# A change to a kernel

A Trainium2 kernel in raw Bass. Each change is traced through the code before it is run; then its result is given, and at the end why.

## The inputs

From the reference program:

~~~python
D_MODEL = 1024
BATCH = 1
SEQ = 2048
DEPTH = 1
DN_HEADS = 4
DN_HEAD_DIM = 128
DN_WIDTH = DN_HEADS * DN_HEAD_DIM
DN_CONV = 5
DN_CHUNK = 64
N_DIR = 2
SWA_Q_HEADS = 8
SWA_KV_HEADS = 2
SWA_HEAD_DIM = 64
SWA_WIDTH = SWA_Q_HEADS * SWA_HEAD_DIM
SWA_KV_WIDTH = SWA_KV_HEADS * SWA_HEAD_DIM
WINDOW = 128
BLOCK = 128
ROPE_THETA = 10000.0
EPS = 1e-6
MIX_WIDTH = DN_WIDTH + SWA_WIDTH
SPLITS = (DN_WIDTH, DN_WIDTH, DN_WIDTH, DN_WIDTH, N_DIR * DN_HEADS, N_DIR * DN_HEADS,
          SWA_WIDTH, SWA_KV_WIDTH, SWA_KV_WIDTH, SWA_WIDTH)
IN_WIDTH = 4 * DN_WIDTH + 2 * N_DIR * DN_HEADS + 2 * SWA_WIDTH + 2 * SWA_KV_WIDTH
CHUNK = 64
N_LEFT_CHUNKS = 8
BAND = (N_LEFT_CHUNKS + 1) * CHUNK
ATT_HEADS = 8
ATT_HEAD_DIM = 64
D_ATT = ATT_HEADS * ATT_HEAD_DIM
D_CONV = D_MODEL // 2
CONV_WIDTH = 3
MAX_REL = 128
N_REL = 2 * MAX_REL + 1
NEG_BIG = -1e30
IN_SIZES = (D_ATT, D_ATT, D_ATT, D_ATT, D_CONV, D_CONV, D_CONV, D_CONV, D_MODEL, D_MODEL)
IN_COLS = sum(IN_SIZES)
def setup_inputs(seed=0):
    out = dict(first_inputs(seed))
    for name, value in second_inputs(seed + 1).items():
        if name != "x":
            out[name + "_2"] = value
    return out
def setup_inputs(seed=0):
    import zlib
    import numpy as np
    out = dict(_drawn_inputs(seed))
    spreads = {}
    factors = {'norm_w': 3.812,
     'dn_out_norm_w': 19.309,
     'swa_q_norm_w': 8.0,
     'swa_k_norm_w': 8.0,
     'swa_sinks': 8.0,
     'rel_bias_2': 64.0,
     'conv_b_2': 64.0,
     'norm_g_2': 8.0,
     'w_att_out_2': 5.694}
    for name, (base, spread) in spreads.items():
        noise = np.random.default_rng([zlib.crc32(name.encode()), seed]).standard_normal(out[name].shape)
        drawn = base * np.exp(spread * noise) if base else spread * noise
        out[name] = __import__('jax').numpy.asarray(drawn.astype(out[name].dtype))
    for name, factor in factors.items():
        out[name] = (out[name] * factor).astype(out[name].dtype)
    return out
~~~

## The kernel

This version passes the check below. Parts that the changes do not touch are left out, as marked.

~~~python
from contextlib import ExitStack
import numpy as np
import concourse.bass as bass
from concourse import mybir
F32 = mybir.dt.float32
F32R = mybir.dt.float32r
I32 = mybir.dt.int32
ALU = mybir.AluOpType
ACT = mybir.ActivationFunctionType
AX_X = mybir.AxisListType.X
P = 128
SEQ = 2048
TILES = SEQ // P
# ... lines 14 to 16 left out
NCOL = 512
GROUPS = SEQ // NCOL
# ... lines 19 to 29 left out
HD = 64
C_ID, C_TRIF, C_TRIB, C_ONES, C_MINF, C_MINB, C_MAXF, C_MAXB = range(8)
C_BAND = 8
N_CONST = 11
LEVELS = (1, 2, 4, 8, 16, 32, 64)
HUGE = 3e38
START = 1
# ... lines 37 to 57 left out
    def sem(self, name):
        self.used.append(self.nc.alloc_semaphore(f"{self.name}_{name}"))
        engines = (self.nc.gpsimd, self.nc.scalar, self.nc.vector, self.nc.tensor, self.nc.gpsimd)
        engines[len(self.used) % len(engines)].sem_inc(self.used[-1], START)
        return self.used[-1]
    def sems(self, name, n):
        return [self.sem(f"{name}{i}") for i in range(n)]
# ... lines 65 to 69 left out
        mm = nc.tensor.matmul(out, al, bh, start=False, stop=(last and i == n - 1))
# ... lines 71 to 88 left out
        at = slice(g * NCOL, (g + 1) * NCOL)
        mm = split_products(nc, out[:, at], [(whi[:, k, :], wlo[:, k, :], hi[:, k, at], lo[:, k, at])
                                             for k in range(KT)])
    return mm
def norm_project(nc, x, norm_row, consts, w_tiles, conv_w, hi, lo, out):
    PAD = DN_TAPS // 2
    LAST = DN_TILES - 1
    PAIRS = TILES // 2
    with Ctx(nc, "np", USED) as c:
        S = range(2)
        raw, whi, wlo = weight_tiles(c)
        wrow = c.sb("wrow", [P, DM])
        ident = c.sb("ident", [P, P])
# ... lines 102 to 110 left out
        const_in = c.sem("const_in")
# ... lines 112 to 117 left out
        turned = c.sems("turned", 2)
# ... lines 119 to 137 left out
        cols = [slice(g * NCOL, (g + 1) * NCOL) for g in range(GROUPS)]
# ... lines 139 to 294 left out
        def _(pe):
            def turn(p):
                for e, t, s, at in rows_of(p):
                    pe.wait_ge(xs_ready[s], t // 4 + 1 + START)
                    pe.wait_ge(h_lo[e], p + START)
                    for k in range(KT):
                        part = slice(k * P, (k + 1) * P)
                        mm = nc.tensor.transpose(pt[e][:, part], xb[s][:, part], ident[:])
                    mm.then_inc(turned[e], 1)
# ... lines 304 to 336 left out
def rows_prepare(nc, w_groups, hi, lo, rows, consts, qkv, pack):
    WR = ROW_GROUP
# ... lines 339 to 342 left out
    with Ctx(nc, "rp", USED) as c:
        S = range(2)
# ... lines 345 to 347 left out
        ob = [c.sb(f"ob{s}", [P, WR]) for s in S]
        ident = c.sb("ident", [P, P])
# ... lines 350 to 361 left out
        const_in = c.sem("const_in")
# ... lines 363 to 390 left out
        def _(sp):
# ... lines 392 to 414 left out
            def store_rows(u):
# ... lines 416 to 418 left out
                sp.dma_start(rows[t, :, g * WR:(g + 1) * WR], ob[s][:]).then_inc(rows_stored[s], 16)
            load_fm(0)
            sp.dma_start(ident[:], consts[:, C_ID * P:(C_ID + 1) * P]).then_inc(const_in, 16)
# ... lines 422 to 424 left out
            sp.dma_start(tri[:], consts[:, C_TRIF * P:(C_TRIB + 1) * P].rearrange("p (a b) -> p a b", a=2)).then_inc(
# ... lines 426 to 506 left out
        def _(act):
            def split_hi(n):
                s = n % 2
                act.wait_ge(w_in[s], 16 * (n // 2) + 16 + START)
                nc.scalar.copy(whi[:, pieces(n % 4), :], raw[s][:]).then_inc(hi_ready[s], 1)
            def front(v):
# ... lines 513 to 516 left out
                nc.scalar.copy(out[v % 2][:, 2, :], v_p[:, 0:2, :].rearrange("p h t -> p (h t)")).then_inc(v_copied, 1)
# ... lines 518 to 520 left out
            def evict(u):
# ... lines 522 to 524 left out
                nc.scalar.copy(ob[s][:], pp[s][:, 0:WR]).then_inc(copied[s], 1)
# ... lines 526 to 531 left out
            for v in range(HALVES):
# ... lines 533 to 545 left out
                nc.scalar.copy(out[s][:, 3:5, :], fm_p[:].rearrange("p (a h) t -> p a (h t)", a=2)).then_inc(fm_copied, 1)
                act.wait_ge(gram_done, v + 1 + START)
                nc.scalar.copy(out[s][:, 6, :], kk_p[:, 0:2, :].rearrange("p h t -> p (h t)")).then_inc(kk_copied, 1)
            evict(UNITS - 1)
        @block.vector
        def _(dve):
# ... lines 552 to 556 left out
            def front(v):
# ... lines 558 to 570 left out
                for dst, frm in ((out[s][:, 1, :], 2), (q_tok[:], 0)):
                    ins = nc.vector.tensor_tensor(dst.rearrange("p (h t) -> p h t", h=2), qk_p[s][:, frm:frm + 2, :],
                                                  norm[:, 2, frm:frm + 2].unsqueeze(2).to_broadcast([P, 2, P]), ALU.mult)
                ins.then_inc(normed[s], 1)
# ... lines 575 to 580 left out
            for v in range(HALVES):
# ... lines 582 to 589 left out
                for d in S:
                    ins = nc.vector.tensor_tensor(out[s][:, 5 * (1 - d), :].rearrange("p (h t) -> p h t", h=2),
                                                  kq_p[:, 0:2, :],
                                                  tri[:, d, :].unsqueeze(1).to_broadcast([P, 2, P]), ALU.mult)
                ins.then_inc(kq_masked, 1)
GA, GB = 2, 4
G_CUM, G_NBETA = range(GA)
G_BETA, G_EREST, G_NBETAE, G_ETOT = range(GB)
def gate_rows_decays(nc, w_group, hi, lo, out, consts, rows, dt_bias, a_log, gates):
    WIDTH = 512
    N = TILES * GATES
    with Ctx(nc, "pg", USED) as c:
# ... lines 602 to 604 left out
        ob = [c.sb(f"ob{s}", [P, WIDTH]) for s in range(2)]
# ... lines 606 to 619 left out
        pk = c.sb("pk", [P, 2, TILES, GA + GB, 4])
# ... lines 621 to 651 left out
        def _(sp):
            def store(t):
                sp.wait_ge(copied[t % 2], t // 2 + 1 + START)
                sp.dma_start(out[t], ob[t % 2][:]).then_inc(stored[t % 2], 16)
            for a, ks in enumerate(pieces):
                sp.dma_start(raw[:, ks, :], w_group[:, ks, :]).then_inc(w_in[a], 16)
            sp.dma_start(logits[:], rows[:, :, BETA_AT:BETA_AT + 2 * GATES].rearrange("t p c -> p t c")).then_inc(
                loaded, 16)
            sp.dma_start(tri[:, 0:2, :], consts[:, C_TRIF * P:(C_TRIB + 1) * P].rearrange(
                "p (a b) -> p a b", a=2)).then_inc(loaded, 16)
            sp.dma_start(tri[:, 2, :], consts[:, C_ONES * P:(C_ONES + 1) * P]).then_inc(loaded, 16)
# ... lines 663 to 668 left out
            for d in range(2):
                sp.dma_start(gates[d].rearrange("t p k -> p t k"), pk[:, d].rearrange("p t k h -> p t (k h)")).then_inc(
# ... lines 671 to 675 left out
        def _(act):
            def evict(t):
# ... lines 678 to 680 left out
                nc.scalar.activation(ob[s][:], pp[s][:], ACT.Silu).then_inc(copied[s], 1)
            for a, ks in enumerate(pieces):
                act.wait_ge(w_in[a], 16 + START)
                nc.scalar.copy(whi[:, ks, :], raw[:, ks, :]).then_inc(hi_ready[a], 1)
# ... lines 685 to 696 left out
            for d in range(2):
                at = slice(4 * d, 4 * d + 4)
                nc.scalar.activation(pk[:, d, :, GA + G_EREST, :], rest[:, :, at], ACT.Exp).then_inc(act_packed, 1)
                nc.scalar.activation(pk[:, d, :, GA + G_ETOT, :],
                                     sums[:, 1, 0:N].rearrange("p (t g) -> p t g", g=GATES)[:, :, at],
                                     ACT.Exp).then_inc(act_packed, 1)
                nc.scalar.copy(pk[:, d, :, G_CUM, :], cum[:, :, at]).then_inc(act_packed, 1)
# ... lines 704 to 706 left out
        def _(dve):
# ... lines 708 to 737 left out
            for d in range(2):
                at = slice(4 * d, 4 * d + 4)
                nc.vector.tensor_copy(pk[:, d, :, GA + G_BETA, :], beta[:, :, at]).then_inc(dve_packed, 1)
                nc.vector.tensor_scalar(pk[:, d, :, G_NBETA, :], beta[:, :, at], -1.0, None, ALU.mult).then_inc(
                    dve_packed, 1)
                nc.vector.scalar_tensor_tensor(out=pk[:, d, :, GA + G_NBETAE, :], in0=beta[:, :, at], scalar=-1.0,
# ... lines 744 to 763 left out
def delta_scan(nc, consts, z_masks, t1_masks, pack, gates, o):
    W = DN_W
    NL = len(LEVELS) - 2
    HP = P // 2
    QP = P // 4
    D = range(2)
    B = range(2)
    at_half = [slice(g * HP, (g + 1) * HP) for g in B]
    cols = [slice(h * P, (h + 1) * P) for h in range(4)]
    with Ctx(nc, "ds", USED) as c:
        ident = c.sb("ident", [P, P])
        idc = c.sb("idc", [P, HP])
        zmask = c.sb("zmask", [P, 2 * NL, QP], I32)
        tmask = c.sb("tmask", [P, 2, QP], I32)
        kk = [c.sb(f"kk{d}", [P, W]) for d in D]
        ga = [c.sb(f"ga{d}", [P, GA, 4]) for d in D]
        pk = [[c.sb(f"pk{d}{b}", [P, 2, 5, W // 2]) for b in B] for d in D]
        gb = [[c.sb(f"gb{d}{b}", [P, GB, 4]) for b in B] for d in D]
        dec = [c.sb(f"dec{d}", [P, 4, P]) for d in D]
        erow = [[c.sb(f"erow{d}{b}", [P, W]) for b in B] for d in D]
        neg_m = [[c.sb(f"neg_m{d}{b}", [P, 4, P]) for b in B] for d in D]
        a_t = [[c.sb(f"a_t{d}{b}", [P, 4, P]) for b in B] for d in D]
        kdec = [[c.sb(f"kdec{d}{b}", [P, 4, P]) for b in B] for d in D]
        qg = [[c.sb(f"qg{d}{b}", [P, 4, P]) for b in B] for d in D]
        vb = [c.sb(f"vb{d}", [P, 4, P]) for d in D]
        t1 = [c.sb(f"t1{d}", [P, 4, HP]) for d in D]
        u = [[c.sb(f"u{d}{b}", [P, 4, HP]) for b in B] for d in D]
        tt = [c.sb(f"tt{d}", [P, 4, HP]) for d in D]
        z = [c.sb(f"z{d}", [P, NL, 4, QP]) for d in D]
        yx = [c.sb(f"yx{d}", [P, 4, HP]) for d in D]
        uf = [c.sb(f"uf{d}", [P, 4, P]) for d in D]
        vd = [c.sb(f"vd{d}", [P, 4, P]) for d in D]
        vnew = [c.sb(f"vnew{d}", [P, 4, P]) for d in D]
# ... lines 797 to 806 stand in the diff
        decay_done = c.sems("decay_done", 2)
        mk_done = c.sems("mk_done", 2)
        m_done = c.sems("m_done", 2)
        t1_done = c.sems("t1_done", 2)
        u1_done = c.sems("u1_done", 2)
# ... lines 812 to 814 left out
        u_copied = c.sems("u_copied", 2)
        tt_done = c.sems("tt_done", 2)
        t_turned = c.sems("t_turned", 2)
        t_copied = c.sems("t_copied", 2)
# ... lines 819 to 822 left out
        uf_copied = c.sems("uf_copied", 2)
        v_gated = c.sems("v_gated", 2)
        gated = c.sems("gated", 2)
        a_ready = c.sems("a_ready", 2)
        ks_done = c.sems("ks_done", 2)
        vd_done = c.sems("vd_done", 2)
        vnew_done = c.sems("vnew_done", 2)
        vnew_copied = c.sems("vnew_copied", 2)
        o_done = c.sems("o_done", 2)
        o_copied = c.sems("o_copied", 2)
        kv_done = c.sems("kv_done", 2)
# ... lines 834 to 840 stand in the diff
            return ap.rearrange("p (h t) -> p h t", h=4)
        def pairs(ap):
            return ap.rearrange("p (c e) t -> p c e t", c=2)
        def packed_heads(d, b, name):
            return pk[d][b][:, :, part(d, name), :].rearrange("p c (e t) -> p c e t", e=2)
# ... lines 846 to 855 left out
                step(i // 2, i % 2, min(3, TILES - 1 - i))
        @block.sync
        def _(sp):
            def load_early(i, d):
                sp.dma_start(kk[d][:].rearrange("p (c w) -> p c w", c=2), pack[tile_of(d, i), :, :, 6, :].rearrange(
# ... lines 861 to 884 stand in the diff
                sp.dma_start(idc[at_half[g], :], consts[at_half[g], C_ID * P + g * HP:C_ID * P + (g + 1) * HP]).then_inc(
                    const_in, 16)
# ... lines 887 to 897 stand in the diff
                load_early(2, d)
            steps(step)
            for d in D:
# ... lines 901 to 912 stand in the diff
                pool.wait_ge(erow_done[d], i + 1 + START)
# ... lines 914 to 920 stand in the diff
                                        ALU.mult).then_inc(a_ready[d], 1)
            def step(j, b, more):
                i = 2 * j + b
                if more:
                    for d in D:
                        intra(i + 1, j + b, 1 - b, d)
# ... lines 927 to 952 stand in the diff
                                        ALU.mult).then_inc(m_done[d], 1)
            def first_level(i, b, d):
                dve.wait_ge(m_done[d], i + 1 + START)
                for g in B:
                    rows = at_half[g]
                    ins = nc.vector.copy_predicated(half(t1[d][rows], 1, d)[:, :, :, 0],
                                                    tmask[rows, d, :].unsqueeze(1).to_broadcast([HP, 4, QP]),
                                                    half(neg_m[d][b][rows, :, at_half[g]], 1, d)[:, :, :, 0])
                ins.then_inc(t1_done[d], 1)
            def first_turn(k, b, d):
                dve.wait_ge(t1_done[d], k + 1 + START)
                nc.vector.transpose(u[d][b][:], t1[d][:]).then_inc(u1_done[d], 1)
            def turn(k, b, n, d):
                dve.wait_ge(u_copied[d], k * NL + n + START)
                nc.vector.transpose(tt[d][:], u[d][b][:]).then_inc(tt_done[d], 1)
            def fill(k, n, d):
                dve.wait_ge(y_done[d], k * NL + n + 1 + START)
# ... lines 970 to 981 stand in the diff
            def state_term(i, b, d):
                dve.wait_ge(ks_done[d], i + 1 + START)
                dve.wait_ge(v_gated[d], i + 1 + START)
                dve.wait_ge(vnew_done[d], i + START)
                for h in range(4):
                    ins = nc.vector.scalar_tensor_tensor(
                        out=vd[d][:, h, :], in0=ps[d][:, 2, cols[h]], scalar=gb[d][b][:, G_NBETAE, h:h + 1],
                        in1=vb[d][:, h, :], op0=ALU.mult, op1=ALU.add)
                ins.then_inc(vd_done[d], 1)
            def next_state(i, b, d):
                dve.wait_ge(kv_done[d], i + 1 + START)
                for h in range(4):
                    ins = nc.vector.scalar_tensor_tensor(out=state[d][:, h, :], in0=state[d][:, h, :],
                                                         scalar=gb[d][b][:, G_ETOT, h:h + 1],
                                                         in1=ps[d][:, 2, cols[h]], op0=ALU.mult, op1=ALU.add)
# ... lines 997 to 1031 stand in the diff
                                          half(id4, LEVELS[n + 1], 1 - d)).then_inc(preset, 1)
# ... lines 1033 to 1039 stand in the diff
                for d in D:
                    if n > 0:
                        turn(0, 0, n, d)
# ... lines 1043 to 1051 stand in the diff
        @block.scalar
        def _(act):
            def differences(i, d, pair):
                act.wait_ge(row_done[d], i + 1 + START)
                if pair == 0:
                    act.wait_ge(m_done[d], i + START)
                    act.wait_ge(a_ready[d], i + START)
                for h in (2 * pair, 2 * pair + 1):
                    ins = nc.scalar.activation(dec[d][:, h, :], ps[d][:, 3, cols[h]], ACT.Abs, scale=-1.0,
                                               bias=ga[d][:, G_CUM, h:h + 1])
                if pair:
                    ins.then_inc(diff_done[d], 1)
            def decays(i, d):
                act.wait_ge(diff_done[d], i + 1 + START)
                nc.scalar.activation(dec[d][:], dec[d][:], ACT.Exp, scale=-1.0).then_inc(decay_done[d], 1)
            def row_exponent(i, b, d):
                nc.scalar.activation(erow[d][b][:], ps[d][:, 3, :], ACT.Exp).then_inc(erow_done[d], 1)
# ... lines 1069 to 1075 stand in the diff
                nc.scalar.copy(half(u[d][b][:], LEVELS[n + 1], 1 - d),
                               packed(ps[d][:, 0, 4 * QP:8 * QP], LEVELS[n + 1])).then_inc(u_copied[d], 1)
            def copy_x(k, d):
# ... lines 1079 to 1084 stand in the diff
                nc.scalar.copy(vnew[d][:], heads(ps[d][:, 2, :])).then_inc(vnew_copied[d], 1)
# ... lines 1086 to 1130 stand in the diff
            rows_of(0, 0)
            for n in range(NL):
                for d in D:
                    copy_u(0, 0, n, d)
                if n == 1:
                    rows_of(1, 1)
# ... lines 1137 to 1142 left out
        def _(pe):
            def row(i, d):
                pe.wait_ge(early_in[d], 32 * i + 32 + START)
                for h in range(4):
                    mm = nc.tensor.transpose(ps[d][:, 3, cols[h]], ga[d][:, G_CUM, h:h + 1].to_broadcast([P, P]),
                                             ident[:])
                mm.then_inc(row_done[d], 1)
            def level_y(k, b, n, d):
# ... lines 1151 to 1153 left out
                else:
                    pe.wait_ge(u_copied[d], k * NL + n + START)
                for h in range(4):
                    for g in B:
                        rows = at_half[g]
                        mm = nc.tensor.matmul(ps[d][rows, 0, h * QP:(h + 1) * QP], neg_m[d][b][rows, h, rows],
                                              half(u[d][b][rows], LEVELS[n + 1], 1 - d)[:, h], start=True, stop=True)
                mm.then_inc(y_done[d], 1)
            def level_u(k, n, d):
                pe.wait_ge(z_done[d], k * NL + n + 1 + START)
                if n > 0:
                    pe.wait_ge(tt_done[d], k * (NL - 1) + n + START)
                for h in range(4):
                    for g in B:
                        rows = at_half[g]
                        mm = nc.tensor.matmul(ps[d][rows, 0, (4 + h) * QP:(5 + h) * QP], (tt if n else t1)[d][rows, h, :],
                                              z[d][rows, n, h, :], start=True, stop=True)
                mm.then_inc(u_done[d], 1)
# ... lines 1172 to 1177 stand in the diff
                        mm = nc.tensor.matmul(ps[d][near, 0, h * HP:(h + 1) * HP], neg_m[d][b][far, h, near],
                                              u[d][b][far, h, :], start=True, stop=True)
                        if h == 3:
                            mm.then_inc(yx_done[d], 1)
# ... lines 1182 to 1188 stand in the diff
            def last_x(k):
                for d in D:
                    pe.wait_ge(yx_copied[d], k + 1 + START)
                    pe.wait_ge(t_copied[d], k + 1 + START)
                for h in range(4):
                    for d in D:
                        near = at_half[d]
                        mm = nc.tensor.matmul(ps[d][near, 0, (4 + h) * HP:(5 + h) * HP], tt[d][near, h, :],
                                              yx[d][near, h, :], start=True, stop=True)
# ... lines 1198 to 1204 stand in the diff
                                          state[d][:, h, :], start=True, stop=True)
                mm.then_inc(ks_done[d], 1)
            def new_values(i, d):
                pe.wait_ge(uf_copied[d], i + 1 + START)
                pe.wait_ge(x_copied[d], i + 1 + START)
                pe.wait_ge(vd_done[d], i + 1 + START)
                for h in range(4):
                    mm = nc.tensor.matmul(ps[d][:, 2, cols[h]], uf[d][:, h, :], vd[d][:, h, :], start=True, stop=True)
                mm.then_inc(vnew_done[d], 1)
            def key_values(i, b, d):
                pe.wait_ge(gated[d], 2 * i + 2 + START)
                pe.wait_ge(vnew_copied[d], i + 1 + START)
                for h in range(4):
# ... lines 1218 to 1267 stand in the diff
            for n in range(NL):
                for d in D:
                    level_y(0, 0, n, d)
                if n == 1:
                    for d in D:
                        pe.wait_ge(erow_done[d], 1 + START)
                        row(1, d)
# ... lines 1275 to 1279 left out
def gates_rope(nc, w_tiles, hi, lo, gate_out, consts, rows, norm_row, cos, sin, out):
    NH = 10
    W = NH * HD
    HH = HD // 2
    KINDS = ((0, 8), (8, 10))
    UNITS = 4 * GROUPS
    PAIRS = TILES // 2
    with Ctx(nc, "gr", USED) as c:
        S = range(2)
# ... lines 1289 to 1291 left out
        ob = [c.sb(f"ob{s}", [P, NCOL]) for s in S]
        ident = c.sb("ident", [P, P])
# ... lines 1294 to 1306 left out
        const_in = c.sem("const_in")
# ... lines 1308 to 1326 left out
        turned = c.sems("turned", 2)
# ... lines 1328 to 1332 left out
        def _(sp):
            def load_x(t):
# ... lines 1335 to 1337 left out
                sp.dma_start(x[t % 4][:], rows[t, :, SWQ_AT:SWQ_AT + W].rearrange("p (h d) -> p h d", h=NH)).then_inc(
# ... lines 1339 to 1349 left out
            def store(u):
                s = u % 2
                sp.wait_ge(copied[s], u // 2 + 1 + START)
                sp.dma_start(gate_out[u // 4, :, (u % 4) * NCOL:(u % 4 + 1) * NCOL], ob[s][:]).then_inc(stored[s], 16)
# ... lines 1354 to 1363 left out
            sp.dma_start(ident[:], consts[:, C_ID * P:(C_ID + 1) * P]).then_inc(const_in, 16)
# ... lines 1365 to 1384 left out
        def _(pool):
            def table(p):
# ... lines 1387 to 1390 left out
                for a, b in ((0, HH), (HH, 0)):
                    for k in range(2):
                        ins = nc.gpsimd.tensor_tensor(sw[s][:, :, k, a:a + HH], tab[s][:, 1, :, a:a + HH],
                                                      wrow[:, k, b:b + HH].unsqueeze(1).to_broadcast([P, 2, HH]),
                                                      ALU.mult)
                ins.then_inc(sin_ready[s], 1)
            def crossed(t):
# ... lines 1398 to 1400 left out
                for a, b in ((0, HH), (HH, 0)):
                    for k, (h0, h1) in enumerate(KINDS):
                        ins = nc.gpsimd.tensor_tensor(
                            xr[s][:, h0:h1, a:a + HH], x[t % 4][:, h0:h1, b:b + HH],
                            sw[t // 2 % 2][:, s, k, a:a + HH].unsqueeze(1).to_broadcast([P, h1 - h0, HH]), ALU.mult)
                ins.then_inc(sined[s], 1)
# ... lines 1407 to 1413 left out
        def _(dve):
# ... lines 1415 to 1418 left out
            def table(p):
                s = p % 2
                dve.wait_ge(tab_in[s], 32 * (p // 2) + 32 + START)
                for k in range(2):
                    ins = nc.vector.tensor_tensor(cw[s][:, :, k, :], tab[s][:, 0],
                                                  wrow[:, k, :].unsqueeze(1).to_broadcast([P, 2, HD]), ALU.mult)
                ins.then_inc(cos_ready[s], 1)
# ... lines 1426 to 1438 left out
            def rotate(t):
# ... lines 1440 to 1446 left out
                for k, (h0, h1) in enumerate(KINDS):
                    ins = nc.vector.tensor_tensor(xc[:, h0:h1, :], x[t % 4][:, h0:h1, :],
                                                  cw[q][:, s, k, :].unsqueeze(1).to_broadcast([P, h1 - h0, HD]),
                                                  ALU.mult)
                ins.then_inc(cosed[s], 1)
# ... lines 1452 to 1456 left out
                dve.wait_ge(turned[s], t // 2 + START)
# ... lines 1458 to 1483 left out
        def _(act):
            def split_hi(n):
# ... lines 1486 to 1490 left out
                nc.scalar.copy(whi[s][:], raw[:]).then_inc(hi_ready[s], 1)
            def evict(u):
# ... lines 1493 to 1495 left out
                nc.scalar.activation(ob[s][:], pp[s][:], ACT.Silu).then_inc(copied[s], 1)
# ... lines 1497 to 1505 left out
            def copy_turned(t):
                s = t % 2
                act.wait_ge(turned[s], t // 2 + 1 + START)
                act.wait_ge(rope_stored, 16 * t + START)
                nc.scalar.copy(yt[:].rearrange("p a t -> p (a t)"), pt[s][:, 0:5 * P]).then_inc(turn_copied[s], 1)
# ... lines 1511 to 1536 left out
        def _(pe):
# ... lines 1538 to 1546 left out
            def turn(t):
                s = t % 2
                pe.wait_ge(scaled[s], t // 2 + 1 + START)
                pe.wait_ge(turn_copied[s], t // 2 + START)
                for a in range(5):
                    mm = nc.tensor.transpose(pt[s][:, a * P:(a + 1) * P], y[s][:, a, :], ident[:])
                mm.then_inc(turned[s], 1)
            pe.wait_ge(const_in, N_CONST + START)
            for p in range(PAIRS):
                unit(2 * p)
                if p > 0:
                    turn(2 * p - 1)
                unit(2 * p + 1)
                turn(2 * p)
            turn(TILES - 1)
def attention(nc, name, consts, load_tile, n_kt, bias_of, bias_shape, load_bias, sink_rows, lanes, shapes, span, out,
# ... lines 1563 to 1567 left out
    S = range(2)
    G = range(2)
    PAIRS = 4
    with Ctx(nc, name, USED) as c:
        ident = c.sb("ident", [P, P])
# ... lines 1573 to 1584 left out
        ob = [c.sb(f"ob{s}", [P, PAIRS, P]) for s in S]
        gb = [c.sb(f"gb{s}", [P, PAIRS, P]) for s in S] if gate_fm is not None else None
# ... lines 1587 to 1590 left out
        const_in = c.sem("const_in")
# ... lines 1592 to 1597 left out
        turned = c.sems("turned", 2)
# ... lines 1599 to 1610 left out
        gate_in = c.sems("gate_in", 2)
# ... lines 1612 to 1632 left out
        def _(sp):
            load_tile(sp, 0, qr, kr, vr, tile_in)
            sp.dma_start(ident[:], consts[:, C_ID * P:(C_ID + 1) * P]).then_inc(const_in, 16)
# ... lines 1636 to 1649 left out
        def _(pe):
            pe.wait_ge(const_in, 16 * n_const + START)
            def scores(now, m):
# ... lines 1653 to 1658 left out
                for a in range(0, n * P, 512):
                    w = min(512, n * P - a)
                    for g in G:
                        rows = slice(HD * g, HD * g + HD)
# ... lines 1663 to 1666 left out
            def turn(now, m, g):
                t, u, s, lo, n, b0 = now
                M = PAIRS * t + m
                pe.wait_ge(exp_done[g], M + 1 + START)
                wait(pe, pt_copied[1 - g], M + g)
                for a in range(n):
                    mm = nc.tensor.transpose(t_ps[:, a * P:(a + 1) * P], pr[m % 2][g][:, a * P:(a + 1) * P], ident[:])
                mm.then_inc(turned[g], 1)
# ... lines 1675 to 1716 left out
        def _(dve):
# ... lines 1718 to 1732 left out
            def finish(now, half):
# ... lines 1734 to 1739 left out
                if gb is not None:
                    pair = slice(2 * half, 2 * half + 2)
                    dve.wait_ge(gate_in[s], 16 * u + 16 + START)
                    dve.wait_ge(half_done[half], t + 1 + START)
                    ins = nc.vector.tensor_tensor(ob[s][:, pair, :], ob[s][:, pair, :], gb[s][:, pair, :], ALU.mult)
                    ins.then_inc(normed[s] if half else half_gated, 1)
# ... lines 1746 to 1795 left out
        def _(act):
            act.wait_ge(const_in, 16 * n_const + START)
            def exponent(now, m, g):
# ... lines 1799 to 1802 left out
                wait(act, turned[g], M - 1)
# ... lines 1804 to 1857 left out
def mix_output(nc, consts, delta_o, norm_row, sw_fm, gate_rows, gate_fm, raw, x, out):
    W = DN_W
    with Ctx(nc, "mo", USED) as c:
        S = range(2)
        ident = c.sb("ident", [P, P])
# ... lines 1863 to 1865 left out
        of = [c.sb(f"of{s}", [P, 2, W]) for s in S]
# ... lines 1867 to 1877 left out
        const_in = c.sem("const_in")
# ... lines 1879 to 1926 left out
        def _(dve):
            def rows(j, t):
# ... lines 1929 to 1948 left out
                nc.vector.tensor_tensor(mix[s][:], mix[s][:], gate[s][:], ALU.mult).then_inc(m["gated"][s], 1)
# ... lines 1950 to 2008 left out
        def _(pe):
            def turn(j, t):
                i, s, u = of_pair(j, t)
                pe.wait_ge(m["gated"][s], u + 1 + START)
                pe.wait_ge(m["lo_ready"][s], u + START)
                for k in range(4):
                    mm = nc.tensor.transpose(pt[s][:, k * P:(k + 1) * P], mix[s][:, k * P:(k + 1) * P], ident[:])
                mm.then_inc(m["turned"][s], 1)
# ... lines 2017 to 2036 left out
def norm_combine(nc, name, x, norm_row, consts, chi, clo, later, w_first, w_raw, w_split):
    PAIRS = TILES // 2
    with Ctx(nc, name, USED) as c:
        S = range(2)
# ... lines 2041 to 2043 left out
        ident = c.sb("ident", [P, P])
# ... lines 2045 to 2048 left out
        const_in = c.sem("const_in")
# ... lines 2050 to 2055 left out
        turned = c.sems("turned", 4)
# ... lines 2057 to 2236 left out
        S = range(2)
# ... lines 2238 to 2245 left out
        ob = [c.sb(f"ob{s}", [P, 2, NCOL]) for s in S]
# ... lines 2247 to 2250 left out
        ident = c.sb("ident", [P, P])
        pp = [c.ps(f"pp{s}", [P, NCOL]) for s in range(BANKS)]
        VT = [c.ps(f"vt{s}", [P, 4, P]) for s in S]
        const_in = c.sem("const_in")
# ... lines 2255 to 2276 left out
        gated = c.sem("gated")
# ... lines 2278 to 2633 left out
def merge_branches(nc, att_fm, yconv, w_att, w_conv, sig, out):
    K4 = 4
    with Ctx(nc, "mb", USED) as c:
        S = range(2)
        G = range(GROUPS)
# ... lines 2639 to 2667 left out
        cols = [slice(g * NCOL, (g + 1) * NCOL) for g in G]
# ... lines 2669 to 2774 left out
        S = range(2)
# ... lines 2776 to 2787 left out
        const_in = c.sem("const_in")
# ... lines 2789 to 2910 left out
    gates = scratch("gates", [2, TILES, P, 4 * (GA + GB)])
# ... lines 2912 to 2958 left out
        at = bass.ds(t * P, P)
# ... lines 2960 to 2969 left out
        at = bass.ds(t * P, P)
# ... lines 2971 to 2987 left out
    consts = np.concatenate([np.eye(P), low, low.T, np.ones((P, P)), np.where(low, 0, -big),
                             np.where(low.T, 0, -big), np.where((~low), 0, big), np.where(~low.T, 0, big),
                             band], axis=1).astype(np.float32)
# ... lines 2991 to 3056 left out
~~~

## The check

Each version is built for the chip and then run in the instruction-level simulator with its race detector on. The run must end, and the outputs must be finite and agree with the reference within bounds. A version can fail by a data race, a semaphore race, a deadlock, NaN or inf, wrong values, a read of memory that it has not written, or a refusal by the build. The simulator fills memory that was never written with NaN and refuses most reads of bytes that still belong to an earlier tile. The race detector takes semaphore waits and drains, with what follows from them, as order. Queue order serves between TensorE's matmuls and transposes, except in the row-tile case below; on another engine it does not order a compute instruction's write after an earlier compute instruction's read, whatever the distance. It also counts as data races, when nothing orders them, two engines on one PSUM bank and 32-partition quadrant, reads included; two matmuls from different row tiles of one tiling mode into one bank and quadrant; and two Pool instructions in which different Q7 cores both read or both write the same 16 partitions, the cores being counted from each operand's start partition. A wait on an engine's compute instruction covers its earlier compute instructions. Most reads of SBUF or PSUM bytes last written under another tensor's name are refused, padding included.

## Change 1, to the kernel above

~~~diff
--- before.py
+++ after.py
@@ -797,10 +797,12 @@
         ob = [c.sb(f"ob{d}", [P, W]) for d in D]
         state = [c.sb(f"state{d}", [P, 4, P]) for d in D]
         ps = [c.ps(f"ps{d}", [P, 4, W]) for d in D]
+        ident_in = c.sem("ident_in")
         const_in = c.sem("const_in")
         preset = c.sem("preset")
         early_in = c.sems("early_in", 2)
         pack_in = [c.sems(f"pack_in{d}", 2) for d in D]
+        gate_in = [c.sems(f"gate_in{d}", 2) for d in D]
         row_done = c.sems("row_done", 2)
         erow_done = c.sems("erow_done", 2)
         diff_done = c.sems("diff_done", 2)
@@ -834,7 +836,7 @@
         state_done = c.sems("state_done", 2)
         stored = c.sems("stored", 2)
         block = c.open_block()
-        N_CONST_DMA = 5
+        N_CONST_DMA = 4
         def tile_of(d, i):
             return i if d == 0 else i * -1 + (TILES - 1)
         def heads(ap):
@@ -861,24 +863,29 @@
                     "c p w -> p c w")).then_inc(early_in[d], 16)
                 sp.dma_start(ga[d][:], gates[d, tile_of(d, i), :, 0:4 * GA].rearrange(
                     "p (k h) -> p k h", h=4)).then_inc(early_in[d], 16)
+            def load_gates(i, b, d):
+                sp.dma_start(gb[d][b][:], gates[d, tile_of(d, i), :, 4 * GA:].rearrange(
+                    "p (k h) -> p k h", h=4)).then_inc(gate_in[d][b], 16)
             def load_pack(i, b, d):
-                sp.dma_start(gb[d][b][:], gates[d, tile_of(d, i), :, 4 * GA:].rearrange(
-                    "p (k h) -> p k h", h=4)).then_inc(pack_in[d][b], 16)
                 sp.dma_start(pk[d][b][:], pack[tile_of(d, i), :, :, 1 - d:6 - d, :].rearrange(
                     "c p r w -> p c r w")).then_inc(pack_in[d][b], 16)
             def step(j, b, more):
                 i = 2 * j + b
+                if more > 1:
+                    for d in D:
+                        sp.wait_ge(ks_done[d], i + 1 + START)
+                        load_pack(i + 2, b, d)
                 if more > 2:
                     for d in D:
                         sp.wait_ge(m_done[d], i + 3 + START)
                         load_early(i + 3, d)
                 for d in D:
+                    if more > 1:
+                        sp.wait_ge(state_done[d], i + 1 + START)
+                        load_gates(i + 2, b, d)
                     sp.wait_ge(o_copied[d], i + 1 + START)
                     sp.dma_start(o[d, tile_of(d, i)], ob[d][:]).then_inc(stored[d], 16)
-                    if more > 1:
-                        sp.wait_ge(state_done[d], i + 1 + START)
-                        load_pack(i + 2, b, d)
-            sp.dma_start(ident[:], consts[:, C_ID * P:(C_ID + 1) * P]).then_inc(const_in, 16)
+            sp.dma_start(ident[:], consts[:, C_ID * P:(C_ID + 1) * P]).then_inc(ident_in, 16)
             for d in D:
                 load_early(0, d)
             for g in B:
@@ -887,11 +894,13 @@
             sp.dma_start(zmask[:], z_masks).then_inc(const_in, 16)
             sp.dma_start(tmask[:], t1_masks).then_inc(const_in, 16)
             for d in D:
+                load_gates(0, 0, d)
                 load_pack(0, 0, d)
             for d in D:
                 sp.wait_ge(m_done[d], 1 + START)
                 load_early(1, d)
             for d in D:
+                load_gates(1, 1, d)
                 load_pack(1, 1, d)
             for d in D:
                 sp.wait_ge(m_done[d], 2 + START)
@@ -901,12 +910,12 @@
                 sp.wait_ge(stored[d], 16 * TILES + START)
         @block.gpsimd
         def _(pool):
-            def gate_v(i, u, b, d):
-                pool.wait_ge(pack_in[d][b], 32 * u + 32 + START)
+            def gate_v(i, b, d):
                 pool.wait_ge(vd_done[d], i + START)
                 nc.gpsimd.tensor_tensor(pairs(vb[d][:]), packed_heads(d, b, "v"), gate(gb[d][b][:, G_BETA, :]),
                                         ALU.mult).then_inc(v_gated[d], 1)
-            def gate_k(i, b, d):
+            def gate_k(i, u, b, d):
+                pool.wait_ge(gate_in[d][b], 16 * u + 16 + START)
                 nc.gpsimd.tensor_tensor(pairs(kdec[d][b][:]), packed_heads(d, b, "k"), gate(gb[d][b][:, G_EREST, :]),
                                         ALU.mult).then_inc(gated[d], 1)
             def gate_q(i, b, d):
@@ -914,7 +923,7 @@
                 nc.gpsimd.tensor_tensor(pairs(qg[d][b][:]), packed_heads(d, b, "q_fm"), pairs(heads(erow[d][b][:])),
                                         ALU.mult).then_inc(gated[d], 1)
             def intra(i, u, b, d):
-                pool.wait_ge(pack_in[d][b], 32 * u + 32 + START)
+                pool.wait_ge(pack_in[d][b], 16 * u + 16 + START)
                 pool.wait_ge(decay_done[d], i + 1 + START)
                 pool.wait_ge(o_done[d], i - 1 + START)
                 nc.gpsimd.tensor_tensor(pairs(a_t[d][b][:]), packed_heads(d, b, "kq"), pairs(dec[d][:]),
@@ -927,26 +936,27 @@
                     for d in D:
                         gate_q(i + 1, 1 - b, d)
                     for d in D:
-                        gate_v(i + 1, j + b, 1 - b, d)
+                        gate_k(i + 1, j + b, 1 - b, d)
                     for d in D:
-                        gate_k(i + 1, 1 - b, d)
+                        gate_v(i + 1, 1 - b, d)
             for d in D:
-                pool.wait_ge(pack_in[d][0], 32 + START)
+                pool.wait_ge(pack_in[d][0], 16 + START)
                 pool.wait_ge(decay_done[d], 1 + START)
                 nc.gpsimd.tensor_tensor(pairs(a_t[d][0][:]), packed_heads(d, 0, "kq"), pairs(dec[d][:]),
                                         ALU.mult).then_inc(a_ready[d], 1)
             for d in D:
                 gate_q(0, 0, d)
             for d in D:
-                gate_v(0, 0, 0, d)
+                gate_k(0, 0, 0, d)
             for d in D:
-                gate_k(0, 0, d)
+                gate_v(0, 0, d)
             steps(step)
         @block.vector
         def _(dve):
-            def lower(i, b, d):
+            def lower_decay(i, b, d):
                 dve.wait_ge(decay_done[d], i + 1 + START)
                 nc.vector.tensor_tensor(neg_m[d][b][:], heads(kk[d][:]), dec[d][:], ALU.mult).then_inc(mk_done[d], 1)
+            def lower_beta(i, b, d):
                 dve.wait_ge(mk_done[d], i + 1 + START)
                 nc.vector.tensor_tensor(neg_m[d][b][:], neg_m[d][b][:],
                                         ga[d][:, G_NBETA, :].unsqueeze(2).to_broadcast([P, 4, P]),
@@ -970,12 +980,7 @@
                 nc.vector.copy_predicated(
                     z[d][:, n], zmask[:, d * NL + n, :].unsqueeze(1).to_broadcast([P, 4, QP]),
                     ps[d][:, 0, 0:4 * QP].rearrange("p (h t) -> p h t", h=4)).then_inc(z_done[d], 1)
-            def last_level(k, b, d):
-                dve.wait_ge(u_copied[d], k * NL + NL + START)
-                dve.wait_ge(vnew_done[d], k + START)
-                for g in B:
-                    ins = nc.vector.tensor_copy(uf[d][at_half[g], :, at_half[g]], u[d][b][at_half[g]])
-                ins.then_inc(uf_copied[d], 1)
+            def last_level(k, d):
                 dve.wait_ge(yx_done[d], k + 1 + START)
                 nc.vector.tensor_copy(yx[d][at_half[d]], ps[d][at_half[d], 0, 0:4 * HP].rearrange(
                     "p (h t) -> p h t", h=4)).then_inc(yx_copied[d], 1)
@@ -997,35 +1002,49 @@
                 ins.then_inc(state_done[d], 1)
             def step(j, b, more):
                 i = 2 * j + b
-                for n in range(NL):
+                def turns(n):
                     if more:
                         for d in D:
-                            if n > 0:
-                                turn(i + 1, 1 - b, n, d)
+                            turn(i + 1, 1 - b, n, d)
+                def fills(n):
+                    if more:
+                        for d in D:
                             fill(i + 1, n, d)
-                    if n == 0:
-                        for d in D:
-                            state_term(i, b, d)
-                    if more > 1 and n == 3:
-                        lower(i + 2, b, 0)
-                    if n == 4:
-                        if more > 1:
-                            first_level(i + 2, b, 0)
-                            first_turn(i + 2, b, 0)
-                        next_state(i, b, 0)
-                if more:
-                    for d in D:
-                        last_level(i + 1, 1 - b, d)
+                fills(0)
+                turns(1)
+                state_term(i, b, 0)
+                fills(1)
+                state_term(i, b, 1)
+                turns(2)
                 if more > 1:
-                    lower(i + 2, b, 1)
+                    lower_decay(i + 2, b, 0)
+                fills(2)
+                if more > 1:
+                    lower_beta(i + 2, b, 0)
+                    first_level(i + 2, b, 0)
+                turns(3)
+                if more > 1:
+                    first_turn(i + 2, b, 0)
+                fills(3)
+                if more > 1:
+                    lower_decay(i + 2, b, 1)
+                    lower_beta(i + 2, b, 1)
+                turns(4)
+                next_state(i, b, 0)
+                fills(4)
+                if more > 1:
                     first_level(i + 2, b, 1)
                     first_turn(i + 2, b, 1)
                 next_state(i, b, 1)
+                if more:
+                    for d in D:
+                        last_level(i + 1, d)
+            for d in D:
+                nc.vector.memset(state[d][:], 0.0).then_inc(preset, 1)
+                nc.vector.memset(uf[d][:], 0.0).then_inc(preset, 1)
             dve.wait_ge(const_in, 16 * N_CONST_DMA + START)
             id4 = idc[:].unsqueeze(1).to_broadcast([P, 4, HP])
             for d in D:
-                nc.vector.memset(state[d][:], 0.0).then_inc(preset, 1)
-                nc.vector.memset(uf[d][:], 0.0).then_inc(preset, 1)
                 nc.vector.tensor_copy(t1[d][:], id4).then_inc(preset, 1)
                 for n in range(NL):
                     nc.vector.tensor_copy(packed(z[d][:, n].rearrange("p h t -> p (h t)"), LEVELS[n + 1]),
@@ -1033,7 +1052,8 @@
             dve.wait_ge(preset, 2 * (3 + NL) + START)
             for d in D:
                 dve.wait_ge(early_in[d], 32 + START)
-                lower(0, 0, d)
+                lower_decay(0, 0, d)
+                lower_beta(0, 0, d)
                 first_level(0, 0, d)
                 first_turn(0, 0, d)
             for n in range(NL):
@@ -1043,9 +1063,11 @@
                     fill(0, n, d)
                 if n == 3:
                     for d in D:
-                        lower(1, 1, d)
+                        lower_decay(1, 1, d)
+                        lower_beta(1, 1, d)
             for d in D:
-                last_level(0, 0, d)
+                last_level(0, d)
+            for d in D:
                 first_level(1, 1, d)
                 first_turn(1, 1, d)
             steps(step)
@@ -1069,7 +1091,7 @@
             def copy_t(k, d):
                 act.wait_ge(t_turned[d], k + 1 + START)
                 rows = at_half[d]
-                turned = ps[d][rows, 1, 0:4 * HP].rearrange("p (h t) -> p h t", h=4)
+                turned = ps[d][rows, 3, 0:4 * HP].rearrange("p (h t) -> p h t", h=4)
                 nc.scalar.copy(half(tt[d][rows], LEVELS[NL], d), half(turned, LEVELS[NL], d)).then_inc(t_copied[d], 1)
             def copy_u(k, b, n, d):
                 act.wait_ge(u_done[d], k * NL + n + 1 + START)
@@ -1079,6 +1101,12 @@
                 act.wait_ge(x_done[d], k + 1 + START)
                 nc.scalar.copy(uf[d][at_half[d], :, at_half[1 - d]], ps[d][at_half[d], 0, 4 * HP:8 * HP].rearrange(
                     "p (h t) -> p h t", h=4)).then_inc(x_copied[d], 1)
+            def copy_near(i, b, d):
+                act.wait_ge(u_copied[d], i * NL + NL + START)
+                act.wait_ge(vnew_done[d], i + START)
+                for g in B:
+                    ins = nc.scalar.copy(uf[d][at_half[g], :, at_half[g]], u[d][b][at_half[g]])
+                ins.then_inc(uf_copied[d], 1)
             def copy_vnew(i, d):
                 act.wait_ge(vnew_done[d], i + 1 + START)
                 act.wait_ge(o_done[d], i + START)
@@ -1086,45 +1114,42 @@
             def copy_o(i, d):
                 act.wait_ge(o_done[d], i + 1 + START)
                 act.wait_ge(stored[d], 16 * i + START)
-                nc.scalar.copy(ob[d][:], ps[d][:, 3, :]).then_inc(o_copied[d], 1)
+                nc.scalar.copy(ob[d][:], ps[d][:, 1, :]).then_inc(o_copied[d], 1)
             def step(j, b, more):
                 i = 2 * j + b
-                for n in range(NL):
-                    if more > 1:
-                        if n == 2:
-                            row_exponent(i + 2, b, 0)
-                        if n == 3:
-                            differences(i + 2, 1, 0)
-                        if n == 4:
-                            row_exponent(i + 2, b, 1)
+                def copies(n):
                     if more:
                         for d in D:
                             copy_u(i + 1, 1 - b, n, d)
+                def prepare(d):
                     if more > 1:
-                        if n == 1:
-                            differences(i + 2, 0, 0)
-                            differences(i + 2, 0, 1)
-                        if n == 2:
-                            decays(i + 2, 0)
-                        if n == 3:
-                            differences(i + 2, 1, 1)
-                        if n == 4:
-                            decays(i + 2, 1)
-                    if n in (2, 3):
-                        copy_vnew(i, n - 2)
+                        differences(i + 2, d, 0)
+                        differences(i + 2, d, 1)
+                        decays(i + 2, d)
+                        row_exponent(i + 2, b, d)
+                for d in D:
+                    copy_near(i, b, d)
+                copies(0)
+                prepare(0)
+                copies(1)
+                prepare(1)
+                copies(2)
+                for d in D:
+                    copy_vnew(i, d)
+                copies(3)
+                copies(4)
+                copy_o(i, 0)
                 if more:
                     for d in D:
                         copy_t(i + 1, d)
                     for d in D:
                         copy_x(i + 1, d)
-                for d in D:
-                    copy_o(i, d)
+                copy_o(i, 1)
             def rows_of(i, b):
                 for d in D:
                     act.wait_ge(early_in[d], 32 * i + 32 + START)
                     differences(i, d, 0)
                     differences(i, d, 1)
-                for d in D:
                     decays(i, d)
                 for d in D:
                     row_exponent(i, b, d)
@@ -1172,6 +1197,7 @@
             def last_y(k, b):
                 for d in D:
                     pe.wait_ge(u_copied[d], k * NL + NL + START)
+                    pe.wait_ge(erow_done[d], min(k + 2, TILES) + START)
                 for h in range(4):
                     for d in D:
                         near, far = at_half[d], at_half[1 - d]
@@ -1182,7 +1208,7 @@
                 for h in range(4):
                     for d in D:
                         near = at_half[d]
-                        mm = nc.tensor.matmul(ps[d][near, 1, h * HP:(h + 1) * HP], u[d][b][near, h, :],
+                        mm = nc.tensor.matmul(ps[d][near, 3, h * HP:(h + 1) * HP], u[d][b][near, h, :],
                                               ident[near, near], start=True, stop=True)
                         if h == 3:
                             mm.then_inc(t_turned[d], 1)
@@ -1198,7 +1224,7 @@
                         if h == 3:
                             mm.then_inc(x_done[d], 1)
             def state_keys(i, u, b, d):
-                pe.wait_ge(pack_in[d][b], 32 * u + 32 + START)
+                pe.wait_ge(pack_in[d][b], 16 * u + 16 + START)
                 pe.wait_ge(state_done[d], i + START)
                 for h in range(4):
                     mm = nc.tensor.matmul(ps[d][:, 2, cols[h]], pk[d][b][:, h // 2, part(d, "k_fm"), cols[h % 2]],
@@ -1218,50 +1244,60 @@
                     mm = nc.tensor.matmul(ps[d][:, 2, cols[h]], kdec[d][b][:, h, :], vnew[d][:, h, :], start=True,
                                           stop=True)
                 mm.then_inc(kv_done[d], 1)
-            def query_state(i, b, d, more):
-                if more > 1:
-                    pe.wait_ge(erow_done[d], i + 3 + START)
-                else:
-                    pe.wait_ge(o_copied[d], i + START)
+            def query_state(i, b, d):
+                pe.wait_ge(gated[d], 2 * i + 2 + START)
+                pe.wait_ge(o_copied[d], i + START)
                 for h in range(4):
-                    nc.tensor.matmul(ps[d][:, 3, cols[h]], qg[d][b][:, h, :], state[d][:, h, :], start=(h == 0),
+                    nc.tensor.matmul(ps[d][:, 1, cols[h]], qg[d][b][:, h, :], state[d][:, h, :], start=(h == 0),
                                      stop=False, skip_group_check=True)
-            def query_new(i, b, d):
+            def query_new(i, b, d, at):
                 pe.wait_ge(a_ready[d], i + 1 + START)
-                for h in range(4):
-                    mm = nc.tensor.matmul(ps[d][:, 3, cols[h]], a_t[d][b][:, h, :], vnew[d][:, h, :], start=False,
+                pe.wait_ge(vnew_copied[d], i + 1 + START)
+                for h in at:
+                    mm = nc.tensor.matmul(ps[d][:, 1, cols[h]], a_t[d][b][:, h, :], vnew[d][:, h, :], start=False,
                                           stop=(h == 3), skip_group_check=True)
-                mm.then_inc(o_done[d], 1)
+                    if h == 3:
+                        mm.then_inc(o_done[d], 1)
             def step(j, b, more):
                 i = 2 * j + b
-                for n in range(NL):
+                def ys(n):
                     if more:
                         for d in D:
                             level_y(i + 1, 1 - b, n, d)
-                    if n == 0:
-                        for d in D:
-                            state_keys(i, j, b, d)
-                    if more > 1 and n == 1:
-                        for d in D:
-                            pe.wait_ge(o_copied[d], i + START)
-                            row(i + 2, d)
-                    if n in (2, 3):
-                        new_values(i, n - 2)
-                    if n == 4:
-                        query_state(i, b, 0, more)
-                        key_values(i, b, 0)
+                def us(n):
                     if more:
                         for d in D:
                             level_u(i + 1, n, d)
+                ys(0)
+                if more > 1:
+                    for d in D:
+                        pe.wait_ge(t_copied[d], i + 1 + START)
+                        row(i + 2, d)
+                us(0)
+                state_keys(i, j, b, 0)
+                ys(1)
+                state_keys(i, j, b, 1)
+                us(1)
+                query_state(i, b, 0)
+                ys(2)
+                query_state(i, b, 1)
+                us(2)
+                new_values(i, 0)
+                ys(3)
+                new_values(i, 1)
+                us(3)
+                key_values(i, b, 0)
+                ys(4)
+                key_values(i, b, 1)
+                us(4)
+                query_new(i, b, 0, range(4))
                 if more:
                     last_y(i + 1, 1 - b)
-                query_state(i, b, 1, more)
-                key_values(i, b, 1)
+                query_new(i, b, 1, range(2))
                 if more:
                     last_x(i + 1)
-                query_new(i, b, 0)
-                query_new(i, b, 1)
-            pe.wait_ge(const_in, 16 * N_CONST_DMA + START)
+                query_new(i, b, 1, range(2, 4))
+            pe.wait_ge(ident_in, 16 + START)
             for d in D:
                 row(0, d)
             pe.wait_ge(preset, 2 * (3 + NL) + START)
~~~

### Trace

1. The diff, in order:
- Semaphores: `ident_in` and four `gate_in[d][b]` are new. `N_CONST_DMA` goes from 5 to 4.
- SP: `load_pack` now loads only `pk[d][b]`, and `load_gates` loads `gb[d][b]`. `load_pack(i + 2, b, d)` moves behind `ks_done[d]`; `load_gates` stays behind `state_done[d]`. `ident` signals `ident_in`.
- Pool: `gate_k` runs before `gate_v`; `gate_k` waits for `gate_in`, and `gate_v` loses its load wait. `intra` counts by 16.
- DVE: `lower` is split, the near copy leaves `last_level`, the step is reordered, and the memsets move earlier.
- ACT: `copy_near` is new on `uf`, `copy_t` reads bank 3, `copy_o` reads bank 1, and the step is reordered.
- PE: `last_y` gains an `erow_done` wait, the turned block goes to bank 3, o goes to bank 1, and the step is reordered.

2. Constants. Are four DMAs left on `const_in`? They are `idc` twice, `zmask` and `tmask`, so 64 + START is right. PE reads `ident` after `ident_in` at 16 + START. DVE reads `idc` and the masks after `const_in`. The moved memsets need no input, and PE still waits for `preset` at 2*(3+5) + START. This closes.

3. Load counts. `pack_in[d][b]` now gets 16 per tile pair. `intra(i+1, j+b, 1-b)` has u = (i+1)//2: i=0 gives u=0 on slot 1, and i=1 gives u=1 on slot 0. `state_keys(i, j, b, d)` uses 16*j+16. `gate_k` uses `gate_in` with the same u. `gate_v` reads `gb`, whose load `gate_k` on the same queue awaited for that d and b. `state_term` reads `gb` after `v_gated`, which follows. This closes.

4. Bank 3. `row(i+2, d)` writes it after `t_copied[d]` i+1, when `copy_t(i)` has read it. Rows of tile i+1 were read before `erow_done` i+2, which `last_y(i)` awaited. `last_y(i+1)` writes the turned block after `erow_done` min(i+3, 16), which is the exponent of tile i+2. For i=14 no row is written, and `last_x(14)` had already awaited `t_copied` 15. In the prologue `last_y(0)` needs `erow_done` 2, which `rows_of(1, 1)` gives. This closes.

5. Bank 1. `query_state` starts with `start=(h == 0)`, which clears the bits of the whole bank (the Trainium skill's PSUM page). The later heads overwrite where bits are clear, and `query_new` adds. No other matmul now targets bank 1 in between, and `o_copied[d]` i + START guards reuse. `query_state` waits for `gated` 2i+2 before reading `qg`. This closes.

6. `copy_near` on ACT. It reads `u[d][b]` of tile i after `u_copied` 5i+5, and it writes `uf` after `vnew_done` i. Can `first_turn(i+2, b, 0)` on DVE overwrite `u[0][b]` too early? DVE ran `turns(1)` first, which waits for `u_copied` 5(i+1)+1; that ACT copy comes after both `copy_near` calls, and a wait covers earlier instructions. `uf`'s memset reaches ACT through `preset`, PE and `u_done`. This closes.

7. Deadlock, middle trip i=4. PE `us(0)` needs `fills(0)`. ACT `copies(0)` then allows `ys(1)`. ACT `prepare(0)` needs `a_ready` 6, from `intra(5)`, which needs `o_done` 4, from PE step 3. `copy_vnew` for d=1 needs `new_values(4, 1)` after `ys(3)`, which needs only `copies(2)`, already issued. `next_state(4, 0)` needs `key_values` before `ys(4)`. `copy_o(4, 0)` precedes `copy_t`, and `query_new(4, 0)` precedes `last_y`. `last_x` needs `last_level`, whose predecessors are all served. No cycle appears.

8. `pk` reuse. The new lines are `sp.wait_ge(ks_done[d], i + 1 + START)` and `load_pack(i + 2, b, d)`. The write covers the slot that tile i uses. Its readers are PE `state_keys` (`k_fm`) and Pool `intra` (`kq`), `gate_q` (`q_fm`), `gate_k` (`k`) and `gate_v` (`v`). `ks_done` covers the PE reader. Does it cover the four Pool reads?
- `state_keys(i, j, b, d)` waits only for `pack_in[d][b]` and `state_done[d]` at i. The latter is `next_state(i-1)`, behind `key_values(i-1)`, which waits for `gated` 2i: tile i-1's gates.
- PE's first printed wait on tile i's gates is in `query_state(i)`: `pe.wait_ge(gated[d], 2 * i + 2 + START)`. It is issued after both `state_keys(i)`.
- DVE's first wait on tile i's gates is `dve.wait_ge(v_gated[d], i + 1 + START)` in `state_term(i)`, which itself waits for `ks_done` i+1. That is downstream of `ks_done`, not before it.

9. Other chains to the gates, with i=0. `load_pack(2, 0, 0)` writes `pk[0][0]`, and Pool reads it in the prologue `gate_q`, `gate_k(0, 0, 0, d)` and `gate_v(0, 0, d)`.
- ACT `differences(1, d, 0)` waits for `a_ready` 1, so only the prologue `a_t` product is ordered; the gates come later on Pool.
- `a_ready` 2, from `intra(1)`, would cover the gates. Its first printed waiter is `differences(2, 0, 0)` in `prepare(0)`, after `copies(0)`. `state_keys(0, 0, 0, 0)` precedes `ys(1)` and needs no `copies(0)`. Even d=1, after `ys(1)`, needs `copies(0)` and not `prepare(0)`.
- SP's earlier waits are `m_done` 1 and 2. `m_done` 2 leads to `decay_done` 2 and then `a_ready` 1, again short of the gates.
- The two memory accesses are on different actors: a DMA write and a Pool read, with no semaphore path.

Lines 1151 to 1153 hold the first-level waits of `level_y` and are left out. No printed line there or elsewhere supplies the missing order.

10. Does the pattern persist? In step i SP has from earlier steps `state_done` i, `o_copied` i and `m_done` i+2. These lead at most to `a_ready` i+1, which is `intra(i)`, and to gates of tile i-1. `gate_q(i)`, `gate_k(i)` and `gate_v(i)` stay unordered with `load_pack(i+2)` for every i up to 13. Under the removed wait on `state_done` i+1, the chain `kv_done`, `vnew_done`, `vd_done`, `v_gated` covered them.

11. Remaining places. `load_gates(i+2)` waits for `state_done` i+1, so `next_state` and, through `v_gated`, all Pool reads of `gb` are over. `intra(i+1)` waits for `o_done` i, which covers `a_t`, `qg` and `kdec` readers of tile i-1, because `key_values` precedes `query_new` on PE. `lower_beta` waits for `mk_done`, and `differences` waits for `m_done` and `a_ready`, so `dec` is safe.

12. Weighing. Banks, counts and waits close, and no cycle is found. The one fault is the early refill of `pk[d][b]`, a write after Pool reads that nothing orders. It is met first in step 0, with tile 2's load against the gates of tile 0. Pool may well finish in time, so values need not go wrong, but the race detector goes by order and is expected to report it.

Verdict before the run: it fails with a data race (chance of passing: 9 in 100).

### Result

The version failed with a data race.

~~~text
RaceCondition: Single-core race (core 0)
WRITE(ds_pk00) without proper synchronization with prior op READ(ds_pk00) which is Pool instruction #104, but this WRITE is only synchronized with Pool instructions through #103. The current op is SDMA packets on HWDGE queue of SP (qSPDynamicHW) engines 0,1,2,3,4,5,6,7,8,9,10,11,12,13,14,15 (#387 on engine 0).
Prior Instruction I-7479 :  PL TensorTensor wait:S[ds_erow_done0]>=2 out=[dt.float32@ds_qg00_set:[[512, 128], [1, 512]]] in=[dt.float32@ds_pk00_set+768:[[2560, 128], [1280, 2], [1, 256]], dt.float32@ds_erow00_set:[[512, 128], [1, 512]]] op=AluOpType.mult  update:S[ds_gated0]++1
Current Instruction I-7215 :  SP DMACopy wait:S[ds_ks_done0]>=2 out=[dt.float32@ds_pk00_set:[[2560, 128], [1280, 2], [1, 1280]]] in=[dt.float32@scratch_pack_set+917760:[[1792, 128], [229376, 2], [1, 1280]]] queue=qSPDynamicHW mode=Copy oob_is_err=True cce_op=AluOpType.bypass single_packet=False ant_dge_precooked=True  update:S[ds_pack_in00]+=16
~~~

## Trying a fix

Steps 8 and 9 found this. The load waiting for `ds_ks_done0>=2` is `load_pack(2, 0, 0)`; the read, Pool #104, is `gate_q(0, 0, 0)` behind `ds_erow_done0>=2`. Order stops at #103. Adding `v_gated[d]` at i + 1 orders every Pool read and retains the early refill.

~~~diff
--- before.py
+++ after.py
@@ -875,4 +875,5 @@
                     for d in D:
                         sp.wait_ge(ks_done[d], i + 1 + START)
+                        sp.wait_ge(v_gated[d], i + 1 + START)
                         load_pack(i + 2, b, d)
                 if more > 2:
~~~

`gate_v(i)` is Pool's last read of `pk[d][b]` for that tile and direction, so its count covers `intra`, `gate_q` and `gate_k`; `ks_done` still covers PE. Pool issues it one step earlier, needing only `vd_done` i, so no cycle arises. Later `v_gated` increments follow the counted ones on Pool. The remaining risk is a second fault among the reordered steps or behind the omitted first-level waits; the printed chains close, so a pass is likely. Chance of passing: 87 in 100.

The patched version passed the check.

The pass confirms under the check that the added order closes the race and hides no second fault; the patched version was not run on a chip. The patch cures the fault. The refill gives up only its overlap with that tile's Pool gate reads and stays ahead of `state_done`. The forecast's "needing only `vd_done` i" is false: queue order also puts `gate_v(i)` behind the waits of `intra(i)`, `gate_q(i)` and `gate_k(i)`, none of which needs this refill.

## Why change 1 failed

The deciding rule, from the check, is that a write needs order after another actor's earlier read, by semaphore waits or drains and what follows from them. Before the change, `state_done` i + 1 gave it: it follows `kv_done`, and `key_values` waits for `gated` 2i + 2, while `v_gated` lies behind `vd_done`. The Trainium skill's overview calls unsynchronised access to one memory a real hazard, so a chip is exposed: an early refill would corrupt the gated products.

The trace in hindsight. Steps 8 and 9 decided it: no wait carried the Pool gate reads to SP, as the message's "through #103" bears out.

One statement in step 10 is false: "the chain `kv_done`, `vnew_done`, `vd_done`, `v_gated` covered them". In the kernel before the change `gate_v` was issued before `gate_k`, so `v_gated` did not cover `gate_k`. That read was covered by `pe.wait_ge(gated[d], 2 * i + 2 + START)` in `key_values`.

Step 9 left open the hidden first-level waits of `level_y`; the race report shows that they supply no order here. The pass of the patched version supports the closures of steps 2 to 7 and 11 under the check.

To carry over. When a buffer's refill is moved to an earlier semaphore, list every reader of that buffer on every engine and check that the new wait follows the last of them, not just the reader that signals it.
